# A change to a kernel

A Trainium2 kernel in raw Bass for eight cores. Each change is traced through the code before it is run; then its result is given, and at the end why.

## The reference

~~~python
import jax, jax.numpy as jnp
from jax import lax
import numpy as np
D_MODEL = 1024
BATCH = 32
SEQ = 256
DEPTH = 1
DEC_BATCH = 8
DEC_SEQ = 4096
PAST_LEN = 512
GRID_W = 64
D_RNN = 1024
RNN_HEADS = 16
RNN_HEAD_DIM = D_RNN // RNN_HEADS
CONV_W = 4
CONV_LEFT = 2
LRU_C = 8.0
D_GMLP = 1024
GMLP_GROUPS = 8
GMLP_GROUP_DIM = D_GMLP // GMLP_GROUPS
CHUNK = 128
D_FF = 2816
N_MOD = 9
EPS = 1e-6
IN_COLS = 2 * D_RNN + 2 * D_GMLP + 2 * D_MODEL
IN_SPLITS = (D_RNN, 2 * D_RNN, 2 * D_RNN + D_GMLP, 2 * D_RNN + 2 * D_GMLP,
             2 * D_RNN + 2 * D_GMLP + D_MODEL)
kernel_name = "hybrid_rglru_gmlp_diffusion_step"
def rms_norm(x, g):
    xf = x.astype(jnp.float32)
    y = xf * lax.rsqrt(jnp.mean(xf * xf, axis=-1, keepdims=True) + EPS)
    return (y * g.astype(jnp.float32)).astype(x.dtype)
def modulate(x, g, shift, scale):
    return rms_norm(x, g) * (1 + scale) + shift
def grid_pos_embed(n_tokens, dtype):
    rows = n_tokens // GRID_W
    t = jnp.arange(rows * GRID_W)
    r = (t // GRID_W).astype(jnp.float32)
    col = (t % GRID_W).astype(jnp.float32)
    q = D_MODEL // 4
    freqs = 1.0 / (10000.0 ** (jnp.arange(q, dtype=jnp.float32) / q))
    ang_r = r[:, None] * freqs
    ang_c = col[:, None] * freqs
    pe = jnp.concatenate([jnp.sin(ang_r), jnp.cos(ang_r), jnp.sin(ang_c), jnp.cos(ang_c)], axis=-1)
    return pe.astype(dtype)
def swiglu(x, w_gate, w_up, w_down):
    return (jax.nn.silu(x @ w_gate) * (x @ w_up)) @ w_down
def centred_dwconv(x, w, b):
    T = x.shape[1]
    xp = jnp.pad(x, ((0, 0), (CONV_LEFT, CONV_W - 1 - CONV_LEFT), (0, 0)))
    out = xp[:, 0:T] * w[0]
    for k in range(1, CONV_W):
        out = out + xp[:, k:k + T] * w[k]
    return out + b
def _lru_combine(lhs, rhs):
    a1, b1 = lhs
    a2, b2 = rhs
    return a1 * a2, a2 * b1 + b2
def rg_lru(x, h0, w_r, b_r, w_i, b_i, lam, reverse):
    B, T, _ = x.shape
    xh = x.reshape(B, T, RNN_HEADS, RNN_HEAD_DIM)
    r = jax.nn.sigmoid(jnp.einsum('bthi,hij->bthj', xh, w_r).reshape(B, T, D_RNN) + b_r)
    i = jax.nn.sigmoid(jnp.einsum('bthi,hij->bthj', xh, w_i).reshape(B, T, D_RNN) + b_i)
    log_a = (LRU_C * r.astype(jnp.float32)) * jax.nn.log_sigmoid(lam.astype(jnp.float32))
    a = jnp.exp(log_a)
    mult = jnp.sqrt(jnp.maximum(-jnp.expm1(2.0 * log_a), 0.0))
    bx = mult * (i * x).astype(jnp.float32)
    a_cum, b_cum = lax.associative_scan(_lru_combine, (a, bx), reverse=reverse, axis=1)
    h = a_cum * h0[:, None].astype(jnp.float32) + b_cum
    return h.astype(x.dtype)
def chunk_gmlp(u, v, g_v, w_s, b_s):
    B, T, _ = v.shape
    n = T // CHUNK
    vn = rms_norm(v, g_v).reshape(B, n, CHUNK, GMLP_GROUPS, GMLP_GROUP_DIM)
    mixed = jnp.einsum('gpq,bnqgc->bnpgc', w_s, vn) + b_s.T[None, None, :, :, None]
    return u * mixed.reshape(B, T, D_GMLP)
def mixer(h, h0_f, h0_b, p):
    z = h @ p['w_in']
    xr, gr, u, v, ga, gb = jnp.split(z, IN_SPLITS, axis=-1)
    xr = centred_dwconv(xr, p['conv_w'], p['conv_b'])
    hf = rg_lru(xr, h0_f, p['w_r'][0], p['b_r'][0], p['w_i'][0], p['b_i'][0], p['lam'][0], False)
    hb = rg_lru(xr, h0_b, p['w_r'][1], p['b_r'][1], p['w_i'][1], p['b_i'][1], p['lam'][1], True)
    y_rnn = jax.nn.gelu(gr) * (hf + hb)
    y_g = chunk_gmlp(jax.nn.gelu(u), jax.nn.gelu(v), p['gmlp_norm'], p['w_s'], p['b_s'])
    merged = jax.nn.sigmoid(ga) * (y_rnn @ p['w_br']) + jax.nn.sigmoid(gb) * (y_g @ p['w_bg'])
    return merged @ p['w_out'], hf[:, -1], hb[:, 0]
def trunk_layer(x, cond, h0_f, h0_b, p):
    m = (jax.nn.silu(cond) @ p['w_mod'] + p['b_mod']).reshape(cond.shape[0], N_MOD, 1, D_MODEL)
    sh1, sc1, g1 = m[:, 0], m[:, 1], m[:, 2]
    sh2, sc2, g2 = m[:, 3], m[:, 4], m[:, 5]
    sh3, sc3, g3 = m[:, 6], m[:, 7], m[:, 8]
    x = x + 0.5 * g1 * swiglu(modulate(x, p['norm1'], sh1, sc1), p['ff1_gate'], p['ff1_up'], p['ff1_down'])
    y, hf, hb = mixer(modulate(x, p['norm2'], sh2, sc2), h0_f, h0_b, p)
    x = x + g2 * y
    x = x + 0.5 * g3 * swiglu(modulate(x, p['norm3'], sh3, sc3), p['ff2_gate'], p['ff2_up'], p['ff2_down'])
    return x, hf, hb
def setup_inputs(seed: int = 0) -> dict:
    key = jax.random.key(seed)
    ks = jax.random.split(key, 40)
    nrm = lambda k, shape, s: jax.random.normal(k, shape, jnp.float32) * s
    gain = lambda k, shape: 1.0 + 0.02 * jax.random.normal(k, shape, jnp.float32)
    L = DEPTH
    a0 = jax.random.uniform(ks[18], (L, 2, D_RNN), jnp.float32, 0.9, 0.999)
    return {
        "x_prompt": nrm(ks[0], (BATCH, SEQ, D_MODEL), 1.0),
        "x_sample": nrm(ks[1], (DEC_BATCH, DEC_SEQ, D_MODEL), 1.0),
        "state_rnn_fwd": nrm(ks[2], (DEC_BATCH, DEPTH, D_RNN), 1.0),
        "state_rnn_bwd": nrm(ks[3], (DEC_BATCH, DEPTH, D_RNN), 1.0),
        "c": nrm(ks[4], (DEC_BATCH, D_MODEL), 1.0),
        "c_ctx": nrm(ks[5], (D_MODEL,), 1.0),
        "w_mod": nrm(ks[6], (L, D_MODEL, N_MOD * D_MODEL), D_MODEL ** -0.5),
        "b_mod": nrm(ks[7], (L, N_MOD * D_MODEL), 0.02),
        "norm1": gain(ks[8], (L, D_MODEL)),
        "norm2": gain(ks[9], (L, D_MODEL)),
        "norm3": gain(ks[10], (L, D_MODEL)),
        "ff1_gate": nrm(ks[11], (L, D_MODEL, D_FF), D_MODEL ** -0.5),
        "ff1_up": nrm(ks[12], (L, D_MODEL, D_FF), D_MODEL ** -0.5),
        "ff1_down": nrm(ks[13], (L, D_FF, D_MODEL), D_FF ** -0.5),
        "w_in": nrm(ks[14], (L, D_MODEL, IN_COLS), D_MODEL ** -0.5),
        "conv_w": nrm(ks[15], (L, CONV_W, D_RNN), CONV_W ** -0.5),
        "conv_b": nrm(ks[16], (L, D_RNN), 0.02),
        "w_r": nrm(ks[17], (L, 2, RNN_HEADS, RNN_HEAD_DIM, RNN_HEAD_DIM), RNN_HEAD_DIM ** -0.5),
        "b_r": nrm(ks[19], (L, 2, D_RNN), 0.02),
        "w_i": nrm(ks[20], (L, 2, RNN_HEADS, RNN_HEAD_DIM, RNN_HEAD_DIM), RNN_HEAD_DIM ** -0.5),
        "b_i": nrm(ks[21], (L, 2, D_RNN), 0.02),
        "lam": jnp.log(a0 / (1.0 - a0)),
        "gmlp_norm": gain(ks[22], (L, D_GMLP)),
        "w_s": nrm(ks[23], (L, GMLP_GROUPS, CHUNK, CHUNK), CHUNK ** -0.5),
        "b_s": gain(ks[24], (L, GMLP_GROUPS, CHUNK)),
        "w_br": nrm(ks[25], (L, D_RNN, D_MODEL), D_RNN ** -0.5),
        "w_bg": nrm(ks[26], (L, D_GMLP, D_MODEL), D_GMLP ** -0.5),
        "w_out": nrm(ks[27], (L, D_MODEL, D_MODEL), D_MODEL ** -0.5),
        "ff2_gate": nrm(ks[28], (L, D_MODEL, D_FF), D_MODEL ** -0.5),
        "ff2_up": nrm(ks[29], (L, D_MODEL, D_FF), D_MODEL ** -0.5),
        "ff2_down": nrm(ks[30], (L, D_FF, D_MODEL), D_FF ** -0.5),
        "norm_f": gain(ks[31], (D_MODEL,)),
    }
def reference(x_prompt, x_sample, state_rnn_fwd, state_rnn_bwd, c, c_ctx,
              w_mod, b_mod, norm1, norm2, norm3, ff1_gate, ff1_up, ff1_down,
              w_in, conv_w, conv_b, w_r, b_r, w_i, b_i, lam, gmlp_norm, w_s, b_s,
              w_br, w_bg, w_out, ff2_gate, ff2_up, ff2_down, norm_f):
    def layer_params(l):
        return dict(w_mod=w_mod[l], b_mod=b_mod[l], norm1=norm1[l], norm2=norm2[l], norm3=norm3[l],
                    ff1_gate=ff1_gate[l], ff1_up=ff1_up[l], ff1_down=ff1_down[l],
                    w_in=w_in[l], conv_w=conv_w[l], conv_b=conv_b[l],
                    w_r=w_r[l], b_r=b_r[l], w_i=w_i[l], b_i=b_i[l], lam=lam[l],
                    gmlp_norm=gmlp_norm[l], w_s=w_s[l], b_s=b_s[l],
                    w_br=w_br[l], w_bg=w_bg[l], w_out=w_out[l],
                    ff2_gate=ff2_gate[l], ff2_up=ff2_up[l], ff2_down=ff2_down[l])
    xc = x_prompt
    zeros = jnp.zeros((x_prompt.shape[0], D_RNN), x_prompt.dtype)
    st_f, st_b = [], []
    for l in range(DEPTH):
        xc, hf, hb = trunk_layer(xc, c_ctx[None], zeros, zeros, layer_params(l))
        st_f.append(hf)
        st_b.append(hb)
    y_prompt = rms_norm(xc, norm_f)
    new_state_rnn_fwd = jnp.stack(st_f, axis=1)
    new_state_rnn_bwd = jnp.stack(st_b, axis=1)
    xs = x_sample + grid_pos_embed(x_sample.shape[1], x_sample.dtype)[None]
    for l in range(DEPTH):
        xs, _, _ = trunk_layer(xs, c, state_rnn_fwd[:, l], state_rnn_bwd[:, l], layer_params(l))
    y_sample = rms_norm(xs, norm_f)
    return (y_prompt, y_sample, new_state_rnn_fwd, new_state_rnn_bwd)
~~~

## The kernel

This version passes the check below. Parts that the changes do not touch are left out, as marked.

~~~python
import contextlib
import math
import numpy as np
import concourse.bass as bass
import concourse.mybir as mybir
from concourse.bass_utils import run_bass_kernel_spmd
F32 = mybir.dt.float32
BF16 = mybir.dt.bfloat16
I32 = mybir.dt.int32
AF = mybir.ActivationFunctionType
ALU = mybir.AluOpType
D = 1024
DFF = 2816
NJ = DFF // 128
# ... lines 15 to 21 stand in the diff
R_CW, R_CB, R_BR, R_BI, R_LAM, R_SF, R_SB = 128, 160, 168, 184, 200, 216, 224
class Lazy:
    def __init__(self, vb, f):
        self.vb = vb
        self.f = f
    def get(self):
        return self.f(self.vb.b)
# ... lines 29 to 34 left out
def res(x):
    return x.get() if isinstance(x, Lazy) else x
class Prog:
    ENG = ("pe", "act", "dve", "pool", "sp")
# ... lines 39 to 46 left out
    def add(self, eng, emit, reads=(), writes=(), dma=False, dur=0.1, tbl=None, cost=0.0, vbs=()):
# ... lines 48 to 83 left out
        self.ops.append(dict(eng=eng, emit=emit, dma=dma, deps=deps, dur=dur, tbl=tbl, cost=cost, vbs=vbs, t=self.now, i=i,
                             grp=g, first=g is not None and self.first))
    def schedule(self, nbanks, lat, pe_lat, dma_lat, switch, bias):
# ... lines 87 to 108 left out
        def at(e, i):
# ... lines 110 to 127 left out
        while len(order) < n:
# ... lines 129 to 146 left out
            t0, e = best
# ... lines 148 to 166 left out
            dur = op["dur"]
# ... lines 168 to 183 left out
            if op["dma"]:
                st = max(end, dma_free)
# ... lines 186 to 210 left out
    def build(self, nc, stack, dma_ring):
# ... lines 212 to 227 left out
        for i, op in enumerate(ops):
# ... lines 229 to 231 left out
            for d in sorted(op["deps"], reverse=True):
# ... lines 233 to 243 left out
                waits.append(d)
# ... lines 245 to 304 left out
def build_nc():
    nc = bass.Bass("TRN2", target_bir_lowering=False)
    P = Prog()
    def din(name, shape):
        return nc.dram_tensor(name, list(shape), F32, kind="ExternalInput").ap()
    def dout(name, shape):
        return nc.dram_tensor(name, list(shape), F32, kind="ExternalOutput").ap()
    def dscr(name, shape, dt):
        return nc.dram_tensor(name, list(shape), dt, kind="Internal").ap()
# ... lines 314 to 323 left out
              "wv": (2, 4096), "wu": (2, 4096), "f1": (4, 4096), "f2": (4, 4096), "wo": (2, 4096),
              "gu2": (11, 4096), "wd2": (8, 2816)}
    WSRC = {k: din("w_" + k, [n, 128, m]) for k, (n, m) in PIECES.items()}
    WSCR = {k: dscr("s_" + k, [n, 128, m], BF16) for k, (n, m) in PIECES.items() if k != "mod"}
    XA = dscr("XA", [NT, 128, 4096], F32)
# ... lines 329 to 334 stand in the diff
    with contextlib.ExitStack() as top:
        INFO = {}
        cur = [16640]
        def al(name, shape, dt, at=None):
            n = int(np.prod(shape[1:])) * (2 if dt == BF16 else 4)
            off = cur[0] if at is None else at
            if at is None:
                cur[0] += (n + GR - 1) // GR * GR
            h = nc.alloc_sbuf_tensor_at(name, list(shape), dt, offset=off)
            INFO[h[:].name] = (off, 2 if dt == BF16 else 4)
            return h
        PS = top.enter_context(nc.psum_tensor("PS", [128, 8, 512], F32))
        psname = PS[:].name
        def keys(ap):
            if isinstance(ap, Lazy):
                return [("vb", ap.vb.i)]
            st = ap.ap
            row = st[0][0]
            lo = hi = ap.offset % row
            for step, n in st[1:]:
                d = step * (n - 1)
# ... lines 356 to 361 left out
        def ks(*aps):
            out = []
            for a in aps:
                if a is not None and not isinstance(a, (int, float)):
                    out.extend(keys(a))
            return out
        def vbs(*aps):
# ... lines 369 to 379 left out
        def bank(v):
            return Lazy(v, lambda b: PS[:, b, :])
        def bankc(v, lo, hi):
            return Lazy(v, lambda b: PS[:, b, lo:hi])
        def mm(out, pairs, rd, start=True, stop=True, claim=(), before=None):
            def emit(e):
# ... lines 386 to 394 left out
        def act(out, in_, func, bias=None, scale=None, accum=None, claim=()):
            def emit(e):
                kw = {}
                if bias is not None:
                    kw["bias"] = bias
                if scale is not None:
                    kw["scale"] = scale
                if accum is not None:
                    kw["accum_out"] = accum
                return e.activation(out=out, in_=res(in_), func=func, **kw)
            P.add("act", emit, ks(in_, bias, scale), ks(out, accum, *claim), dur=0.17 + 0.00085 * cols(out) + (0.1 if bias is not None else 0.0),
                  tbl=TSET[func], vbs=vbs(in_))
        def tt(eng, out, in0, in1, op):
            P.add(eng, lambda e: e.tensor_tensor(out=out, in0=res(in0), in1=res(in1), op=op), ks(in0, in1), ks(out),
                  dur=0.15 + 0.00104 * cols(out), vbs=vbs(in0, in1))
        def ts(eng, out, in0, s1, s2, op0, op1=None):
            if op1 is None:
                P.add(eng, lambda e: e.tensor_scalar(out=out, in0=res(in0), scalar1=s1, scalar2=None, op0=op0), ks(in0, s1), ks(out),
                      dur=0.15 + 0.0008 * cols(out), vbs=vbs(in0))
            else:
                P.add(eng, lambda e: e.tensor_scalar(out=out, in0=res(in0), scalar1=s1, scalar2=s2, op0=op0, op1=op1),
                      ks(in0, s1, s2), ks(out), dur=0.15 + 0.0008 * cols(out), vbs=vbs(in0))
        def stt(out, in0, scalar, in1, op0, op1):
            P.add("dve", lambda e: e.scalar_tensor_tensor(out=out, in0=res(in0), scalar=scalar, in1=res(in1), op0=op0, op1=op1),
                  ks(in0, scalar, in1), ks(out), dur=0.18 + 0.0011 * cols(out), vbs=vbs(in0, in1))
        def cp(eng, out, in_):
            P.add(eng, lambda e: e.tensor_copy(out=out, in_=res(in_)), ks(in_), ks(out), dur=0.12 + 0.0005 * cols(out), vbs=vbs(in_))
        def memset(eng, ap, val):
            P.add(eng, lambda e: e.memset(ap, val), (), ks(ap), dur=0.1 + 0.0005 * cols(ap))
        ISSUE = {"sp": 0.08, "act": 0.08, "pool": 0.9}
        def dcost(ap, scale):
            sz = 2 if ap.dtype == BF16 else 4
            n = 1
            for _, m in ap.ap:
                n *= m
# ... lines 430 to 436 stand in the diff
        XM = al("XM", [128, 8, 512], BF16)
        HM = al("HM", [128, 8, 512], BF16)
        YG = al("YG", [128, 8, 512], BF16)
        ZB = al("ZB", [128, 8, 512], BF16)
        SQ = al("SQ", [128, 8, 512], BF16)
        NW = 4
        WR = [al("WR%d" % i, [128, 4096], BF16) for i in range(NW)]
        off = lambda t: INFO[t[:].name][0]
        hoff = [cur[0], cur[0] + NJ * 1024]
        H = [al("H%d" % i, [128, NJ, 512], BF16) for i in range(2)]
        M2 = [al("M2%d" % i, [128, 8, 512], F32, at=hoff[i]) for i in range(2)]
        VN = [al("VN%d" % i, [128, 4, D], BF16, at=hoff[i]) for i in range(2)]
        UT = [al("UT%d" % i, [128, 512], F32, at=hoff[0] + 8192 + 2048 * i) for i in range(4)]
        soff = cur[0]
        cur[0] = soff + 25344
        class Pool:
            def __init__(self, tag, spec):
                self.r = {}
                for nm, (n, cols, dt, at) in spec.items():
                    sz = cols * (2 if dt == BF16 else 4)
                    self.r[nm] = [al("%s%s%d" % (tag, nm, i), [128, cols], dt, at=at + sz * i) for i in range(n)]
                self.i = {nm: 0 for nm in spec}
            def get(self, nm):
                i = self.i[nm]
                self.i[nm] = i + 1
                return self.r[nm][i % len(self.r[nm])]
        o = hoff[1]
        PF = Pool("F", {"TH": (8, 520, F32, o), "TI": (8, 520, F32, o + 16640), "BB": (3, 520, F32, o + 33280),
                        "XC": (3, 520, F32, o + 39520), "XCB": (2, 528, BF16, o + 45760), "HF": (3, 512, F32, o + 39520)})
        assert o + 47872 <= cur[0]
# ... lines 467 to 479 stand in the diff
        NTMP = 4
        TMP = [al("TMP%d" % i, [128, 512], F32) for i in range(NTMP)]
        BD = al("BD", [128, 2, 2, 8, 128], BF16)
        GVB = al("GVB", [128, D], F32)
        WST = al("WST", [128, 8, 128], BF16)
        BSH = al("BSH", [2, 8, 128], BF16)
# ... lines 486 to 494 left out
        ONES = al("ONES", [128, 128], BF16)
# ... lines 496 to 510 left out
        def temp():
            t = TMP[tcnt[0] % NTMP]
            tcnt[0] += 1
            return t
# ... lines 515 to 523 left out
        def piece(kind, idx, first=False):
# ... lines 525 to 543 left out
        def mod_group(i, slots=None, stage=None):
            b = nb()
            for h in range(2):
# ... lines 547 to 560 left out
                def emit(e, w=w, h=h):
# ... lines 562 to 577 left out
        def norm_sq(xg, hh):
            act(SQ[:, 4 * hh:4 * hh + 4, :], xg[:, 4 * hh:4 * hh + 4, :], AF.Square)
        def norm_mm():
            b = nb()
            mm(bank(b), [(ONES[:], SQ[:, m, :]) for m in range(8)], [SQ[:], ONES[:]])
            return b
        rcnt = [0]
        def norm_rs(b, rs):
            rcnt[0] += 1
            P.grp, P.first = ("R", rcnt[0]), True
            act(rs[:], bank(b), AF.Ln, bias=EPSC[:, 0:1], scale=1.0 / D)
            P.first = False
            act(rs[:], rs[:], AF.Exp, scale=-0.5)
            P.grp = None
        def norm_apply(t, xg, k, rs, out, m, tm=None):
            c_ = cond(t)
            tm = temp() if tm is None else tm
            stt(tm[:], xg[:, m, :], NS[:, c_, k, m:m + 1], rs[:], ALU.mult, ALU.mult)
            act(out[:, m, :], tm[:], AF.Identity, bias=sh_ap(c_, k, m))
        def pos_add(t, xg, m):
            if t >= 8:
                return
            v = xg[:, m, :].rearrange("p (a b) -> p a b", b=64)
            if m < 4:
                tv = TAB[:, m, 8 * t:8 * t + 8].unsqueeze(2).broadcast_to([128, 8, 64])
            else:
                tv = TAB[:, m - 4, :].unsqueeze(1).broadcast_to([128, 8, 64])
            tt("dve", v, v, tv, ALU.add)
        def ff_gu(which, tiles, first):
            hold = {}
            def step(j):
# ... lines 609 to 612 left out
                for (xm, h) in tiles:
# ... lines 614 to 617 left out
                    for (b, a) in ((bg, 0), (bu, 1)):
                        mm(bank(b), [(wv[:, a, kc, jj * 128:(jj + 1) * 128], xm[:, kc, :]) for kc in range(8)], [w[:], xm[:]],
                           claim=(sg[:],) if a == 0 else (), before=bg if a == 1 else None)
# ... lines 621 to 623 left out
        def ff_d(which, tiles, first):
            def step(m):
                w = piece("wd%d" % which, m, first)
                for (t, xg, h) in tiles:
                    b = nb()
                    cut = NJ - 3 if m == 0 else NJ
                    mm(bank(b), [(w[:, j * 128:(j + 1) * 128], h[:, j, :]) for j in range(cut)],
                       [w[:, 0:2816], h[:, 0:cut, :]], stop=(cut == NJ))
                    if cut < NJ:
                        mm(bank(b), [(w[:, j * 128:(j + 1) * 128], h[:, j, :]) for j in range(cut, NJ)],
                           [w[:, 0:2816], h[:, cut:NJ, :]], start=False)
                    stt(xg[:, m, :], bank(b), GH[:, cond(t), 0 if which == 1 else 2, m:m + 1], xg[:, m, :], ALU.mult, ALU.add)
            return [(4.75 * len(tiles), lambda m=m: step(m)) for m in range(8)]
# ... lines 637 to 644 left out
        def wx_slice(pl, c, first):
            sl = pl.get("WX")
            i, q = c // 4, c % 4
            src = slice(q * 1024, (q + 1) * 1024)
            if first:
                ld("pool", sl[:], WSRC["wx"][i][:, src], cast=True)
                st("sp", WSCR["wx"][i][:, src], sl[:], [("W", "wx", i, q)])
            else:
                ld("sp", sl[:], WSCR["wx"][i][:, src], [("W", "wx", i, q)])
            return sl, 0
        def conv(pl, p, c, hm, w, o, jobs):
            b = nb()
            xc = pl.get("XC")
            xcb = pl.get("XCB")
            mm(bank(b), [(w[:, o + kc * 128:o + (kc + 1) * 128], hm[:, kc, :]) for kc in range(8)], [w[:, o:o + 1024], hm[:]],
               claim=(xc[:, 0:512],))
            W = width(p)
            tap = lambda k: vt(R_CW + 8 * k + c)
            if p < 8:
# ... lines 664 to 666 left out
                for k in (2, 1, 0):
                    n0 = 3 - k
                    stt(xc[:, n0:512], bankc(b, 0, 512 - n0), tap(k), xc[:, n0:512], ALU.mult, ALU.add)
                    if p == 7 and k < 2:
                        stt(xc[:, 512:513], bankc(b, 510 + k - 1, 510 + k), tap(k), xc[:, 512:513], ALU.mult, ALU.add)
                    if p > 0:
                        stt(xc[:, 0:n0], XRC[:, c, k:3], tap(k), xc[:, 0:n0], ALU.mult, ALU.add)
                if p < 7:
                    cp("dve", XRC[:, c, 0:3], bankc(b, 509, 512))
            else:
                act(xc[:, 0:512], bank(b), AF.Identity, bias=vt(R_CB + c), scale=tap(2))
                x3 = xc[:, 0:512].rearrange("p (s l) -> p s l", l=256)
                for k, lo, hi in ((1, 1, 256), (0, 2, 256), (3, 0, 255)):
                    stt(x3[:, :, lo:hi], Lazy(b, lambda q, k=k, lo=lo, hi=hi: PS[:, q, :].rearrange("p (s l) -> p s l", l=256)[:, :, lo + k - 2:hi + k - 2]),
                        tap(k), x3[:, :, lo:hi], ALU.mult, ALU.add)
            act(xcb[:, 0:W], xc[:, 0:W], AF.Copy)
            jobs[(p, c)] = (xc, xcb)
        def gate(pl, p, c, d, xcv, jobs, s0=0, W=512):
            xc, xcb = xcv
            dc = 8 * d + c
            th = pl.get("TH")
            ti = pl.get("TI")
            spans = [(0, 512)] + ([(512, 513)] if W > 512 else [])
            for lo, hi in spans:
# ... lines 691 to 697 stand in the diff
            W = j["W"]
            stt(j["ti"][:, 0:W], j["ti"][:, 0:W], 1.0, j["xc"], ALU.add, ALU.mult)
        def ex1(pl, j, g):
            W, dc = j["W"], j["dc"]
            A = j["th"][:, 0:W]
            j["bb"] = pl.get("BB")
            P.grp, P.first = g, True
            act(A, A, AF.Exp, bias=L4[:, dc:dc + 1], scale=L4[:, dc:dc + 1], claim=(j["bb"][:, 0:W],))
            P.grp, P.first = None, False
            j["g"] = g
            stt(j["bb"][:, 0:W], A, 0.99999994, A, ALU.min, ALU.mult)
        def ex2(j):
            B = j["bb"][:, 0:j["W"]]
            P.grp = j["g"]
            act(B, B, AF.Ln, bias=ONEC[:, 0:1], scale=-1.0)
            P.grp = None
        def ex3(j):
            B = j["bb"][:, 0:j["W"]]
            P.grp = j["g"]
            act(B, B, AF.Exp, bias=LNH[:, 0:1], scale=0.5)
            P.grp = None
        def bx(j):
            W = j["W"]
            tt("dve", j["bb"][:, 0:W], j["bb"][:, 0:W], j["ti"][:, 0:W], ALU.mult)
# ... lines 722 to 724 left out
        def scan_f(p, c, j):
            bb, A, W, h = j["bb"], j["th"], j["W"], j["ti"]
            if p < 8:
                s0 = 1 if p == 0 else 0
# ... lines 729 to 737 left out
        def scan_b(p, c, j):
            bb, A, h = j["bb"], j["th"], j["ti"]
            if p < 8:
                init = vt(R_SB + c) if p == 7 else CAR[:, 1, c:c + 1]
                scan(h[:, 0:512][:, ::-1], A[:, 0:512][:, ::-1], bb[:, 0:512][:, ::-1], init)
                if p > 0:
                    cp("dve", CAR[:, 1, c:c + 1], h[:, 0:1])
            else:
                for s_ in range(2):
                    q = slice(256 * s_, 256 * s_ + 256)
                    scan(h[:, q][:, ::-1], A[:, q][:, ::-1], bb[:, q][:, ::-1], 0.0)
                cp("dve", STB[:, 2 * (p - 8):2 * (p - 8) + 2, c], h[:, 0:512].rearrange("p (s l) -> p s l", l=256)[:, :, 0])
        def yr(c, jb, hf, g):
            bb = jb["ti"][:, 0:512]
            tt("dve", bb, bb, hf, ALU.add)
            tt("dve", g[:, c, :], g[:, c, :], bb, ALU.mult)
        clock = [0.0]
        def weave(main, sides):
# ... lines 756 to 758 left out
            t0 = clock[0]
# ... lines 760 to 773 left out
        tk8 = lambda t: t[:].rearrange("p a b -> p (a b)")
        def ld_x(t, xg, r=()):
            ld("sp", tk8(xg), xin[t], r)
        def st_xa(eng, t, xg):
            st(eng, XA[t], tk8(xg), [("XA", t)])
# ... lines 779 to 782 left out
        def ld_hm(t):
            ld("sp", tk8(HM), HMS[t], [("HM", t)])
        def norm_sides(t, k, xg, rs, out, tq0, tq1, tm, ta, da, own=True):
            r = [] if tq0 is None else [(tq0, lambda: norm_sq(xg, 0))]
            r += [(tq1, lambda: norm_sq(xg, 1)), (tm, lambda: norm_rs(norm_mm(), rs))]
            for m in range(8):
                r.append((ta + da * m, lambda m=m: norm_apply(t, xg, k, rs, out, m, SQT[m % 4] if own else None)))
            return r
        def final_sides(t, xg, rs, tq0, tq1, tm, ta, da):
            def yf(m):
                stt(xg[:, m, :], xg[:, m, :], VT[:, R_NF + m:R_NF + m + 1], rs[:], ALU.mult, ALU.mult)
            r = [(tq0, lambda: norm_sq(xg, 0)), (tq1, lambda: norm_sq(xg, 1)), (tm, lambda: norm_rs(norm_mm(), rs))]
            for m in range(8):
                r.append((ta + da * m, lambda m=m: yf(m)))
            for q in range(4 if t == 0 else 1):
                n = 2 if t == 0 else 8
                r.append((ta + da * (q * n + n - 0.5), lambda q=q, n=n: st("sp" if t == 0 else "pool", yout[t][:, q * n * 512:(q + 1) * n * 512],
                                                                           xg[:, q * n:(q + 1) * n, :].rearrange("p a b -> p (a b)"), [("Y", t, q)])))
            return r
        def TC(t, i, hm, yg, gg, xg):
            return dict(t=t, vn=VN[i], m2=M2[i], hm=hm, yg=yg, gg=gg, xg=xg)
        def gr_steps(Ts, first):
            held = {}
            def step(T, c):
                if c not in held:
                    held[c] = held[c + 1] = held[c + 2] = held[c + 3] = piece("wg", c // 4, first)
                w = held[c]
                o = (c % 4) * 1024
                b = nb()
# ... lines 812 to 818 stand in the diff
                if "w" not in held:
                    held["w"] = [piece("wv", 0, first), piece("wv", 1, first)]
                hm, vn = T["hm"], T["vn"]
                gvs = []
                r = 4 * (T["t"] % 2) + n
# ... lines 824 to 830 stand in the diff
                    act(vn[:, n, h * 512:(h + 1) * 512], gv[:], AF.Square, accum=SSV[:, 2 * r + h:2 * r + h + 1])
                    gvs.append(gv)
                tt("dve", RSV[:, r:r + 1], SSV[:, 2 * r:2 * r + 1], SSV[:, 2 * r + 1:2 * r + 2], ALU.add)
                ts("dve", RSV[:, r:r + 1], RSV[:, r:r + 1], 1.0 / D, EPS, ALU.mult, ALU.add)
                tt("pool", RSV[:, r:r + 1], RSV[:, r:r + 1], NEGH[:, 0:1], ALU.pow)
                for h in range(2):
                    stt(vn[:, n, h * 512:(h + 1) * 512], gvs[h][:], RSV[:, r:r + 1], GVB[:, h * 512:(h + 1) * 512], ALU.mult, ALU.mult)
            return [(3.5, lambda T=T, n=n: step(T, n)) for n in range(4) for T in Ts]
        def u_steps(Ts, first):
            held = {}
            gu = {}
            lag = 3 if len(Ts) == 1 else 1
            def um(T, g):
                if g % 4 == 0 and (g, "w") not in held:
                    held["w"] = piece("wu", g // 4, first)
                    held[(g, "w")] = 1
                w = held["w"]
                o = (g % 4) * 1024
# ... lines 849 to 854 stand in the diff
                b = nb()
                vn = T["vn"]
                def emit(e):
                    e.matmul(PS[:, b.b, :].rearrange("p (a b) -> p a b", b=128), lhsT=ONES[0:2, :],
                             rhs=BSH[0:2, g, :].unsqueeze(1).broadcast_to([2, 4, 128]), start=True, stop=False)
                    ins = None
                    for n in range(4):
# ... lines 862 to 868 stand in the diff
                    for T in Ts:
                        um(T, g)
                if 0 <= g - lag < 8:
                    for T in Ts:
                        mix(T, g - lag)
            return [(2.4 * len(Ts), lambda g=g: step(g)) for g in range(8 + lag)]
        def f_steps(loop, Ts, first):
            held = {}
            kind = "f1" if loop == 1 else "f2"
            def step(T, f):
                if f % 2 == 0 and f not in held:
                    held[f] = held[f + 1] = piece(kind, f // 2, first)
                w = held[f]
                hm, m2 = T["hm"], T["m2"]
# ... lines 883 to 885 left out
                ta = temp()
                mm(bank(bg), [(w[:, o + kc * 128:o + (kc + 1) * 128], hm[:, kc, :]) for kc in range(8)], [w[:], hm[:]], claim=(ta[:],))
# ... lines 888 to 898 left out
        def out_steps(Ts, first):
            held = {}
            def step(T, m):
                if m % 4 == 0 and m not in held:
                    held[m] = held[m + 1] = held[m + 2] = held[m + 3] = piece("wo", m // 4, first)
                w = held[m]
                xg = T["xg"]
                o = (m % 4) * 1024
                b = nb()
                mg = T["yg"]
                mm(bank(b), [(w[:, o + kc * 128:o + (kc + 1) * 128], mg[:, kc, :]) for kc in range(8)], [w[:], mg[:]])
                stt(xg[:, m, :], bank(b), GH[:, cond(T["t"]), 1, m:m + 1], xg[:, m, :], ALU.mult, ALU.add)
# ... lines 911 to 930 left out
        for nm, at in (("0", off(BD)), ("1", off(GVB)), ("2", soff + 16384), ("3", off(HM))):
            STQ.append(al("STQ" + nm, [128, 2048], F32, at=at))
        P.now = 6.0
# ... lines 934 to 968 left out
        P.now = 6.0
        for m in range(8):
            norm_apply(9, XG[1], 0, RS[1], YG, m, SQT[m % 4])
        def bsh():
            ld("sp", GVB[0:1, :], bs_d[:, :])
            hi = BSH[0:1, :, :].rearrange("o g p -> o (g p)")
            cp("dve", hi, GVB[0:1, :])
            lo = TMP[0]
            lob = al("BSLO", [1, D], BF16, at=INFO[lo[:].name][0])
            tt("dve", lob[:], GVB[0:1, :], hi, ALU.subtract)
            st("sp", BSHS[0:1, :], hi, ["BSHS0"])
            st("sp", BSHS[1:2, :], lob[:], ["BSHS1"])
        def consts():
            ld("sp", BSH[:].rearrange("o g p -> o (g p)"), BSHS[:, :], ["BSHS0", "BSHS1"])
            ld("sp", GVB[:], gvb_d[:, :])
            ld("pool", WST[:].rearrange("p g q -> p (g q)"), wst_d[:, :])
            for d in range(2):
                ld("pool", BD[:, d].rearrange("p a c n -> p (a c n)"), bd_d[d])
        T8 = TC(8, 0, HM, YG, ZB, XG[1])
        T9 = TC(9, 1, XM, SQ, G9, XG[0])
        sides = [(60, lambda: ld_x(0, XGT, ks(H[1][:, 7, :]))),
                 (45, lambda: mod_group(2)), (100, lambda: mod_group(3)), (140, lambda: mod_group(4))]
# ... lines 991 to 1028 stand in the diff
        def c_e1(k):
            for j in jobs(k):
                ex1(PC, j, ("C", k))
        def c_e2(k):
            for j in jobs(k):
# ... lines 1034 to 1067 stand in the diff
        ld_xa(8, XG[1])
        main = f_steps(2, Ts, True) + out_steps(Ts, True)
# ... lines 1070 to 1095 stand in the diff
                        slot = held["w"] = WR[wcnt[0] % NW]
                        wcnt[0] += 1
                        ld("sp", slot[:], WSCR["wx"][c // 4], wx_keys(c // 4))
                    conv(PF, p, c, HM, held["w"], (c % 4) * 1024, J)
                    a, n, s0 = win(p)
                    st("pool", XCS[c][:, a:a + n], J[(p, c)][0][:, s0:s0 + n], [("XC", c, p)])
                def fscan(p, c):
                    j = J[(p, c, 0)]
                    bx(j)
                    scan_f(p, c, j)
                    a, n, s0 = win(p)
                    st("pool", HFS[c][:, a:a + n], j["ti"][:, s0:s0 + n], [("HF", c, p)])
                def fe1(p, c):
                    j = J[(p, c, 0)]
                    ex1(PF, j, (p, GF(p, c), 0 if (p, c, 1) not in J else 1))
                    ex2(j)
                    ex3(j)
                for c in range(8):
                    t0 = 19 + 5.6 * c
                    sides += [(t0, lambda p=p, c=c, held=held: fconv(p, c, held)),
# ... lines 1116 to 1129 left out
        Ts = {t: TC(t, 0, HM, YG, ZB, XG[(7 - t) % 2]) for t in range(8)}
# ... lines 1131 to 1134 left out
        sides = norm_sides(7, 1, XG[1], RS[1], HM, None, 0.1, 7, 8, 1.4)
# ... lines 1136 to 1161 left out
        for c in range(8):
            t0 = 36 + 22 * c
# ... lines 1164 to 1173 left out
        HFB = {}
        def b_ldxc(p, c):
            xc = PF.get("XC")
            xcb = PF.get("XCB")
# ... lines 1178 to 1182 left out
        def b_ldhf(p, c):
            hf = HFB[c] = PF.get("HF")
# ... lines 1185 to 1188 left out
        def b_gate(p, c):
            xc, xcb = J[(p, c)]
# ... lines 1191 to 1202 left out
        for A in range(7, -1, -1):
            xg = Ts[A]["xg"]
            main = ff_gu(2, [(XM, H[0])], False) + ff_d(2, [(A, xg, H[0])], False)
            sides = final_sides(A, xg, RS[0], 100, 114, 118, 121, 2.4)
            if A >= 1:
                B = A - 1
                T = Ts[B]
                main += f_steps(1, [T], False) + f_steps(2, [T], False) + out_steps([T], False)
                for c in range(8):
                    t0 = 6 + 8.3 * c
# ... lines 1213 to 1226 left out
def make_in_maps(inputs):
# ... lines 1228 to 1244 left out
    def gu(wg, wu):
# ... lines 1246 to 1269 left out
    for kind, nm in enumerate(("w_r", "w_i")):
# ... lines 1271 to 1317 left out
~~~

## The check

Each version is built for the chip and then run in the instruction-level simulator with its race detector on. The run must end, and the outputs must be finite and agree with the reference within bounds. A version can fail by a data race, a semaphore race, a deadlock, NaN or inf, wrong values, a read of memory that it has not written, or a refusal by the build. The simulator fills memory that was never written with NaN and refuses most reads of bytes that still belong to an earlier tile.

## Change 1, to the kernel above

~~~diff
--- before.py
+++ after.py
@@ -15,7 +15,7 @@
 NT = 10
 EPS = 1e-6
 GR = 32
-DMABW = 270000.0
+DMABW = 320000.0
 SWITCH_BIAS = 6.0
 PE_LAT = 0.15
 R_C0, R_C1, R_BMOD, R_N1, R_N2, R_N3, R_NF = 0, 8, 16, 88, 96, 104, 112
@@ -329,6 +329,8 @@
     HMS = dscr("HMS", [NT, 128, 4096], BF16)
     XCS = dscr("XCS", [8, 128, 5120], F32)
     HFS = dscr("HFS", [8, 128, 5120], F32)
+    XC2 = dscr("XC2", [2, 8, 128, 512], F32)
+    HF2 = dscr("HF2", [2, 8, 128, 512], F32)
     XB = dscr("XB", [2, 128, 4096], F32)
     XM3 = dscr("XM3", [3, 128, 4096], BF16)
     BSHS = dscr("BSHS", [2, D], BF16)
@@ -430,7 +432,7 @@
             return n * sz * scale / DMABW
         def ld(eng, out, in_, r=(), cast=False):
             P.add(eng, lambda e: e.dma_start(out=out, in_=in_), list(r), ks(out), dma=True, dur=ISSUE[eng],
-                  cost=dcost(out, 2.6 if cast else 1.0))
+                  cost=dcost(out, 2.0 if cast else 1.0))
         def st(eng, out, in_, w=()):
             P.add(eng, lambda e: e.dma_start(out=out, in_=in_), ks(in_), list(w), dma=True, dur=ISSUE[eng], cost=dcost(in_, 1.0))
         XG = [al("XG%d" % i, [128, 8, 512], F32) for i in range(2)]
@@ -467,13 +469,13 @@
         sq = off(SQ)
         PD = Pool("D", {"TH": (4, 520, F32, soff), "TI": (4, 520, F32, soff + 8320), "BB": (3, 520, F32, soff + 16640),
                         "XC": (2, 520, F32, sq), "XCB": (2, 528, BF16, sq + 4160), "WX": (1, 1024, BF16, soff + 22912)})
-        x0, x1 = off(XG[0]), off(XG[1])
+        x0 = off(XG[0])
+        P0 = Pool("Z", {"TH": (6, 520, F32, o), "TI": (6, 520, F32, o + 12480), "BB": (3, 520, F32, o + 24960),
+                        "XC": (3, 520, F32, o + 31200), "XCB": (2, 528, BF16, o + 37440), "WX": (4, 1024, BF16, o + 39552)})
+        assert o + 47744 <= cur[0]
         PC = Pool("C", {"TH": (4, 520, F32, soff), "TI": (4, 520, F32, soff + 8320), "BB": (4, 520, F32, soff + 16640),
-                        "XC": (3, 520, F32, x0 + 8192), "XCB": (1, 528, BF16, x0 + 14432), "WX": (3, 1024, BF16, hoff[1] + 16384)})
-        PC.r["XC"].append(al("CXC3", [128, 520], F32, at=hoff[0] + 16384))
-        PC.r["WX"].append(al("CWX3", [128, 1024], BF16, at=hoff[0] + 18464))
-        PC.r["XCB"].append(al("CXCB1", [128, 528], BF16, at=hoff[0] + 20512))
-        PC.r["XCB"] += [al("CXCB%d" % (2 + i), [128, 528], BF16, at=x1 + 1056 * i) for i in range(2)]
+                        "XC": (3, 512, F32, hoff[0] + 16384), "HF": (8, 512, F32, off(XG[1])), "XCB": (4, 512, BF16, x0 + 8192)})
+        PC.r["XC"] += [al("CXC%d" % (3 + i), [128, 512], F32, at=(hoff[1] + 16384, x0 + 12288)[i // 3] + 2048 * (i % 3)) for i in range(5)]
         G9 = al("G9", [128, 8, 512], BF16, at=x0)
         XGT = al("XGT", [128, 8, 512], F32, at=soff)
         RS = [al("RS%d" % i, [128, 512], F32) for i in range(2)]
@@ -691,7 +693,7 @@
                 for kind, dst, hb in ((0, th, HBR), (1, ti, HBI)):
                     b = nb()
                     mm(bankc(b, 0, hi - lo), [(BD[:, d, kind, c, :], xcb[:, s0 + lo:s0 + hi])],
-                       [BD[:, d, kind, c, :], xcb[:, s0 + lo:s0 + hi]])
+                       [BD[:, d, kind, c, :], xcb[:, s0 + lo:s0 + hi]], claim=(dst[:, lo:hi],))
                     act(dst[:, lo:hi], bankc(b, 0, hi - lo), AF.Tanh, bias=hb[:, dc:dc + 1], scale=0.5)
             jobs[(p, c, d)] = dict(th=th, ti=ti, W=W, xc=xc[:, s0:s0 + W], dc=dc)
         def ix(j):
@@ -812,7 +814,8 @@
                 hm = T["hm"]
                 mm(bank(b), [(w[:, o + kc * 128:o + (kc + 1) * 128], hm[:, kc, :]) for kc in range(8)], [w[:], hm[:]])
                 act(T["gg"][:, c, :], bank(b), AF.Gelu_apprx_tanh)
-            return [(1.75, lambda T=T, c=c: step(T, c)) for T in Ts for c in range(8)]
+            return [(1.75, lambda T=T, c=c: step(T, c)) for c in range(8) for T in Ts]
+        vcnt = [-1]
         def v_steps(Ts, first):
             held = {}
             def step(T, n):
@@ -824,7 +827,8 @@
                 for h in range(2):
                     w = held["w"][h]
                     b = nb()
-                    gv = temp()
+                    vcnt[0] += 1
+                    gv = temp() if vcnt[0] % 4 < 2 else UT[vcnt[0] // 4 % 2 * 2 + vcnt[0] % 2]
                     mm(bank(b), [(hm[:, kc, n * 128:(n + 1) * 128], w[:, kc * 512:(kc + 1) * 512]) for kc in range(8)],
                        [hm[:], w[:]], claim=(gv[:],))
                     act(gv[:], bank(b), AF.Gelu_apprx_tanh)
@@ -849,6 +853,7 @@
                 b = nb()
                 hm = T["hm"]
                 t = gu[(T["t"], g)] = UT[(g * len(Ts) + Ts.index(T)) % 4]
+                gu[(T["t"], g, "b")] = b
                 mm(bank(b), [(w[:, o + kc * 128:o + (kc + 1) * 128], hm[:, kc, :]) for kc in range(8)], [w[:], hm[:]], claim=(t[:],))
                 act(t[:], bank(b), AF.Gelu_apprx_tanh)
             def mix(T, g):
@@ -862,7 +867,7 @@
                         ins = e.matmul(PS[:, b.b, n * 128:(n + 1) * 128], lhsT=vn[:, n, g * 128:(g + 1) * 128],
                                        rhs=WST[:, g, :], start=False, stop=(n == 3))
                     return ins
-                P.add("pe", emit, ks(ONES[:], BSH[:], WST[:], vn[:]), ks(bank(b)), dur=0.5, vbs=(b,))
+                P.add("pe", emit, ks(ONES[:], BSH[:], WST[:], vn[:]) + [("vo", gu[(T["t"], g, "b")].i)], ks(bank(b)), dur=0.5, vbs=(b,))
                 tt("dve", T["yg"][:, g, :], gu[(T["t"], g)][:], bank(b), ALU.mult)
             def step(g):
                 if g < 8:
@@ -991,38 +996,86 @@
         for m in range(8):
             sides.append((90 + 2 * m, lambda m=m: pos_add(0, XGT, m)))
         sides += norm_sides(0, 0, XGT, RS[0], ZB, 108, 112, 118, 122, 3)
-        sides.append((150, lambda: st("sp", XM3[2], tk8(ZB), [("XM3", 2)])))
         sides += [(205, lambda: norm_sq(XG[0], 0))]
         weave(ff_gu(1, [(XM, H[0]), (YG, H[1])], True) + ff_d(1, [(8, XG[0], H[0]), (9, XG[1], H[1])], True), sides)
         STQ.clear()
         bsh()
         consts()
-        norm_sq(XG[0], 1)
-        norm_rs(norm_mm(), RS[0])
+        J = {}
+        WXH = {}
+        TT = (8, 9)
+        HMX = {8: HM, 9: XM}
+        def n2(t, xg, hm):
+            rs = RS[t - 8]
+            if t == 9:
+                norm_sq(xg, 0)
+            norm_sq(xg, 1)
+            norm_rs(norm_mm(), rs)
+            for m in range(8):
+                norm_apply(t, xg, 1, rs, hm, m)
+            st_xa("sp", t, xg)
+        def z_front(c):
+            WXH[c] = wx_slice(P0, c, True)
+            for t in TT:
+                w, o = WXH[c]
+                conv(P0, t, c, HMX[t], w, o, J)
+                st("pool", XC2[t - 8, c], J[(t, c)][0][:, 0:512], [("XC2", t, c)])
+        def z_gates(c):
+            for t in TT:
+                gate(P0, t, c, 0, J[(t, c)], J)
+        def z_ix(c):
+            for t in TT:
+                ix(J[(t, c, 0)])
+        def z_e(c):
+            js = [J[(t, c, 0)] for t in TT]
+            for j in js:
+                ex1(P0, j, ("Z", c))
+            for j in js:
+                ex2(j)
+            for j in js:
+                ex3(j)
+        def z_scan(c):
+            for t in TT:
+                j = J[(t, c, 0)]
+                bx(j)
+                scan_f(t, c, j)
+                st("pool", HF2[t - 8, c], j["ti"][:, 0:512], [("HF2", t, c)])
+        def n1_sides(t, xg, tl, out=XM):
+            r = [(tl, lambda: ld_x(t, xg))]
+            for m in range(8):
+                r.append((50 + 1.4 * m, lambda m=m: pos_add(t, xg, m)))
+            r += norm_sides(t, 0, xg, RS[0], out, 62, 66, 70, 77, 2.2)
+            return r
+        sides = [(0.2, lambda: n2(8, XG[0], HM)), (6, lambda: n2(9, XG[1], XM)), (26, lambda: ld_x(0, XG[1]))]
         for m in range(8):
-            norm_apply(8, XG[0], 1, RS[0], HM, m)
-        st_xa("sp", 8, XG[0])
-        J = {}
-        def GF(p, c):
-            return c // 2
-        WXH = {}
-        def c_front(k):
-            T = (T8, T9)[k % 2]
-            for c in (2 * (k // 2), 2 * (k // 2) + 1):
-                if k % 2 == 0:
-                    WXH[c] = wx_slice(PC, c, True)
-                w, o = WXH[c]
-                conv(PC, T["t"], c, T["hm"], w, o, J)
+            sides.append((44 + 2 * m, lambda m=m: pos_add(0, XG[1], m)))
+        for c in range(8):
+            t0 = 17 + 11 * c
+            sides += [(t0, lambda c=c: z_front(c)), (t0 + 8, lambda c=c: z_gates(c)), (t0 + 13, lambda c=c: z_ix(c)),
+                      (t0 + 15, lambda c=c: z_e(c)), (t0 + 19, lambda c=c: z_scan(c))]
+        sides += n1_sides(1, XG[0], 24, YG)
+        sides += [(96, lambda: st("sp", XM3[2], tk8(YG), [("XM3", 2)]))]
+        sides += [(45, lambda: mod_group(5)), (85, lambda: mod_group(6))]
+        sides.append((101, lambda: norm_sq(XG[1], 0)))
+        weave(ff_gu(1, [(ZB, H[0])], False) + ff_d(1, [(0, XG[1], H[0])], False), sides)
         def kk(k):
             return 8 + k % 2, (2 * (k // 2), 2 * (k // 2) + 1)
+        def c_front(k):
+            t, cs = kk(k)
+            for c in cs:
+                xc = PC.get("XC")
+                xcb = PC.get("XCB")
+                ld("pool", xc[:], XC2[t - 8, c], [("XC2", t, c)])
+                J[(t, c)] = (xc, xcb)
         def c_gates(k):
             t, cs = kk(k)
-            for d in range(2):
-                for c in cs:
-                    gate(PC, t, c, d, J[(t, c)], J)
+            for c in cs:
+                xc, xcb = J[(t, c)]
+                act(xcb[:], xc[:], AF.Copy)
+                gate(PC, t, c, 1, J[(t, c)], J)
         def jobs(k):
             t, cs = kk(k)
-            return [J[(t, c, d)] for d in range(2) for c in cs]
+            return [J[(t, c, 1)] for c in cs]
         def c_ix(k):
             for j in jobs(k):
                 ix(j)
@@ -1034,34 +1087,28 @@
                 ex2(j)
             for j in jobs(k):
                 ex3(j)
+        CHF = {}
+        def c_hf(k):
+            t, cs = kk(k)
+            for c in cs:
+                hf = CHF[(t, c)] = PC.get("HF")
+                ld("pool", hf[:], HF2[t - 8, c], [("HF2", t, c)])
         def c_scan(k):
             t, cs = kk(k)
             for j in jobs(k):
                 bx(j)
             for c in cs:
-                scan_f(t, c, J[(t, c, 0)])
+                scan_b(t, c, J[(t, c, 1)])
             for c in cs:
-                scan_b(t, c, J[(t, c, 1)])
-        def c_yr(k):
-            t, cs = kk(k)
-            for c in cs:
-                yr(c, J[(t, c, 1)], J[(t, c, 0)]["ti"][:, 0:512], (T8, T9)[k % 2]["gg"])
-        def n9():
-            norm_sq(XG[1], 0)
-            norm_sq(XG[1], 1)
-            norm_rs(norm_mm(), RS[1])
-            for m in range(8):
-                norm_apply(9, XG[1], 1, RS[1], XM, m)
-            st_xa("sp", 9, XG[1])
-        sides = [(2, n9), (1, lambda: c_front(0)), (9, lambda: c_gates(0)), (13, lambda: c_ix(0))]
-        for c in range(8):
-            t0 = 17 + 22 * c
-            sides += [(t0, lambda c=c: c_e1(c)), (t0 + 3.5, lambda c=c: c_e2(c)), (t0 + 9, lambda c=c: c_scan(c)),
-                      (t0 + 12, lambda c=c: c_yr(c))]
-            if c < 7:
-                sides += [(t0 + 3, lambda c=c: c_front(c + 1)), (t0 + 13, lambda c=c: c_gates(c + 1)),
-                          (t0 + 18, lambda c=c: c_ix(c + 1))]
-        sides += [(100, lambda: mod_group(5)), (150, lambda: mod_group(6)), (180, lambda: mod_group(7))]
+                yr(c, J[(t, c, 1)], CHF[(t, c)][:], (T8, T9)[k % 2]["gg"])
+        sides = [(0.5, lambda: st_xa("pool", 0, XG[1]))]
+        sides += norm_sides(0, 1, XG[1], RS[0], YG, None, 0.1, 5, 6, 1.4, False)
+        sides += [(18, lambda: st("pool", HMS[0], tk8(YG), [("HM", 0)]))]
+        for k in range(8):
+            t0 = 4 + 17 * k
+            sides += [(t0 - 36, lambda k=k: c_front(k)), (t0, lambda k=k: c_gates(k)), (t0 + 4, lambda k=k: c_ix(k)),
+                      (t0 + 6, lambda k=k: c_e1(k)), (t0 + 9, lambda k=k: c_e2(k)), (max(t0 - 20, 17.2), lambda k=k: c_hf(k)), (t0 + 14, lambda k=k: c_scan(k))]
+        sides += [(40, lambda: mod_group(7))]
         Ts = [T8, T9]
         main = gr_steps(Ts, True) + v_steps(Ts, True) + u_steps(Ts, True) + f_steps(1, Ts, True)
         weave(main, sides)
@@ -1070,26 +1117,23 @@
         sides = [(56.5, lambda: ld_xa(9, XG[0])), (56.6, lambda: ld("sp", tk8(XM), XM3[2], [("XM3", 2)]))]
         sides += [(72, lambda: st("pool", XB[0], tk8(XG[1]), [("XB", 0)]))]
         weave(main, sides)
-        def n1_sides(t, xg, tl):
-            r = [(tl, lambda: ld_x(t, xg))]
-            for m in range(8):
-                r.append((50 + 1.4 * m, lambda m=m: pos_add(t, xg, m)))
-            r += norm_sides(t, 0, xg, RS[0], XM, 62, 66, 70, 77, 2.2)
-            return r
-        for A in range(8):
+        def GF(p, c):
+            return c // 2
+        for A in range(1, 8):
             xg = XG[A % 2]
             xo = XG[1 - A % 2]
             p = A - 1
             main = ff_gu(1, [(XM, H[0])], False) + ff_d(1, [(A, xg, H[0])], False)
-            if A == 0:
-                sides = norm_sides(8, 2, XG[1], RS[0], HM, 0.1, 0.2, 4, 6, 1.2, False) + norm_sides(9, 2, XG[0], RS[1], ZB, 4.1, 4.2, 8, 16, 1.2)
-                sides += [(17, lambda: st("pool", XM3[0], tk8(HM), [("XM3", 0)])), (26, lambda: st("pool", XM3[1], tk8(ZB), [("XM3", 1)])), (0.1, lambda: st("pool", XB[1], tk8(XG[0]), [("XB", 1)])),
-                          (28, lambda: ld_x(0, XG[0]))]
+            if A == 1:
+                sides = norm_sides(8, 2, XG[1], RS[0], YG, 0.1, 0.2, 4, 6, 1.2, False) + norm_sides(9, 2, XG[0], RS[1], ZB, 4.1, 4.2, 8, 16, 1.2)
+                sides += [(17, lambda: st("pool", XM3[0], tk8(YG), [("XM3", 0)])), (26, lambda: st("pool", XM3[1], tk8(ZB), [("XM3", 1)])), (0.1, lambda: st("pool", XB[1], tk8(XG[0]), [("XB", 1)])),
+                          (0.05, lambda: ld_hm(0)), (28, lambda: ld_x(1, XG[1]))]
                 for m in range(8):
-                    sides.append((40 + 1.2 * m, lambda m=m: pos_add(0, XG[0], m)))
+                    sides.append((40 + 1.2 * m, lambda m=m: pos_add(1, XG[1], m)))
             else:
                 sides = norm_sides(p, 1, xo, RS[1], HM, None, 0.1, 5, 6, 1.4)
                 sides += [(0.2, lambda p=p, xo=xo: st_xa("pool", p, xo)), (18, lambda p=p: st_hm(p, HM))]
+            if A >= 1:
                 held = {}
                 def fconv(p, c, held):
                     if c % 4 == 0:
~~~

### Trace

1. Hunks in order.
   - `DMABW` and the cast factor feed `dcost` only.
   - DRAM scratch `XC2` and `HF2`, each [2,8,128,512] F32, is new.
   - Pool `P0` is laid over `hoff[1]` and the `soff` area. `PC` gets 8 `XC`, 8 `HF` on `XG[1]` and 4 `XCB`.
   - `gate` gains `claim=(dst[:, lo:hi],)`.
   - `gr_steps` swaps its loop order. `v_steps` takes half its `gv` from `UT`.
   - `mix` gains a read key `("vo", ...)`.
   - The forward pass of tiles 8 and 9 moves into a new weave beside tile 0's first FFN (`z_front`, `z_gates`, `z_ix`, `z_e`, `z_scan`).
   - The backward pass is rebuilt from `XC2` and `HF2` (`c_front`, `c_gates`, `c_hf`, `c_scan`).
   - The loop over A starts at 1. Tile 8's third norm goes to `YG`, and `ld_hm(0)` is added.

2. Space. Before H, `cur` is 16640 + 32768 (XG) + 40960 (five bf16 buffers) + 32768 (WR) = 123136. So hoff[0]=123136, hoff[1]=145664, soff=168192, and `cur` becomes 193536.
   - `P0` holds TH 12480, TI to 24960, BB to 31200, XC to 37440, XCB to 39552, WX to 47744. The end is 193408, below 193536, so the assert holds.
   - `PC` XC slots 0-2 end at hoff[0]+22528, slots 3-5 at hoff[1]+22528, and slots 6-7 at x0+16384. XCB covers x0+8192..12288, beside G9's first 8192 bytes. These do not overlap.

3. Are the new scratch reads preceded by writes? `z_front` does `st("pool", XC2[t - 8, c], ..., [("XC2", t, c)])`, and `c_front` reads with that same key in a later weave. `z_scan` writes `("HF2", t, c)`, and `c_hf` reads it. The shapes are all [128,512] F32. The keys order the DMAs through recorded dependencies, so no read is early.

4. The new weave's big buffers.
   - `n2(8)` at 0.2 writes HM, and `n2(9)` at 6 writes XM, while main reads ZB.
   - `ld_x(1, XG[0])` at 24 follows `n2(8)`, and `ld_x(0, XG[1])` at 26 follows `n2(9)` and its store.
   - YG gets tile 1's norm at 77 to 92.4 and is stored to `XM3[2]` at 96. Later `XM3[2]` is loaded into XM for A=1, which matches.
   - `norm_sq(XG[1], 0)` at 101 comes after tile 1's norm has finished with its square scratch.
   Nothing here loses data by the printed times.

5. The `P0` slots, by hand. `Pool.get` returns `self.r[nm][i % len(self.r[nm])]` and keeps no record of who still uses a slot. `"XC": (3, 520, F32, o + 31200)` gives three slots. `conv` calls `pl.get("XC")` once per tile, so each `z_front(c)` takes two.
   - z_front(0), at t0=17: tile 8 takes XC[0], tile 9 takes XC[1].
   - z_front(1), at 28: tile 8 takes XC[2], tile 9 takes XC[0].
   - z_front(2), at 39: tile 8 takes XC[1], tile 9 takes XC[2].
   The question is whether channel c is finished with its XC when z_front(c+1) is recorded.

6. Readers of `xc`. In `z_front` the readers of the finished `xc` are the copy to `xcb` and the `XC2` store, both recorded at once. `gate` keeps `xc=xc[:, s0:s0 + W]` in the job, and `ix` reads it: `stt(j["ti"][:, 0:W], j["ti"][:, 0:W], 1.0, j["xc"], ALU.add, ALU.mult)`. `z_ix(c)` is listed at `t0 + 13`, while z_front(c+1) is at `t0 + 11`.
   - c=0: front(1) is at 28 and ix(0) at 30. Before ix(0), `conv(P0, 9, 1, ...)` has written XC[0]. ix(0) of tile 8 then multiplies tile 8's input gate for channel block 0 by tile 9's convolution output for block 1.
   - c=1: job (8,1) holds XC[2]. front(2) at 39 writes XC[2] for (9,2), and ix(1) runs at 41.
   - c=6: t0=83. Its tile 8 slot is i=12, so XC[0]. front(7) at 94 takes i=14 (XC[2]) and i=15 (XC[0]), before ix(6) at 96.
   - c=7 has no successor and stays right.
   So tile 8 is hit for c=0..6, while tile 9's slot survives each time.

7. Could something undo this? Dependencies from `P.add` follow recorded order. The overwrite waits for the old readers, and `ix`, recorded later, waits for the overwrite, so the access is ordered and no race appears. The body of `weave` is partly left out. The side lists are written out of time order (`(96, ...)` before `(45, ...)`), and the times mean something only if entries are taken by time. On that reading 28 precedes 30. The replaced code had `c_ix(0)` at 13 and `c_front(1)` at 20, so its multiply came before the next fronts.

8. The other `P0` tags. XCB has 2 slots, and gates(c) at t0+8 precede front(c+1) at t0+11. TH and TI have 6 slots at two per c: gates(c+1) at t0+19 and gates(c+2) at t0+30 are within three generations, and scan(c) is at t0+19. BB has 3 slots, and z_e(c+1) at t0+26 follows scan(c). WX has 4 slots. Only XC is short.

9. The backward weave. XC has 8 slots at two per k, with front 36 ahead of a period of 17. front(k+4) comes at t0+32, past ix(k) at t0+4. TH and TI have 4 slots: gates(k+2) is at t0+34 and scan(k) at t0+14. HF has 8 slots. Its first load at 17.2 follows the last `norm_apply` read of XG[1] at 15.8. `HMS[0]` is stored from YG at 18, before `u_steps` writes YG after 56.

10. `v_steps` with `UT`. vcnt 2,3 take UT[0],UT[1] and vcnt 6,7 take UT[2],UT[3]. They sit at hoff[0]+8192 and up, above VN[0], and are consumed within the step. Operands remain SBUF F32 for ACT and DVE. The claims and the `("vo", ...)` key only add ordering. How the scheduler treats them is in omitted lines, and nothing printed closes a cycle.

11. Effect of step 6. `bx` uses the wrong `ti`, and `scan_f(8, c, ...)` the `bb` made from it, so hf of tile 8 is wrong in seven of eight channel blocks. That tile's prompt sequences feed `new_state_rnn_fwd` and, through `HF2` and `yr`, `y_prompt`. The numbers stay finite, because the slot holds valid convolution outputs of ordinary size, and they are unrelated to the right ones.

12. Weighing. The fault in steps 5 and 6 holds on every schedule once the sides are recorded by time. No race, unwritten read or build refusal was found ahead of it. The forecast is finite but wrong outputs for tile 8. The remaining doubt is in the unseen `weave` lines.

Verdict before the run: it gives wrong values (chance of passing: 8 in 100).

### Result

The version gave wrong values.

~~~text
output 0 (32, 256, 1024): relative error 2.975e-01 (under 2e-2 is asked for); farthest at (20, 242, 478): -2.5649144649505615 for 3.5625782012939453
output 1 (8, 4096, 1024): relative error 4.750e-03 (under 2e-2 is asked for); farthest at (6, 1805, 141): -0.5979555249214172 for -0.6714051365852356
output 2 (32, 1, 1024): relative error 9.226e-01 (under 2e-2 is asked for); farthest at (13, 0, 297): 17.433032989501953 for 1.3478714227676392
output 3 (32, 1, 1024): relative error 2.848e-03 (under 2e-2 is asked for); farthest at (22, 0, 101): 8.161225318908691 for 8.19990348815918
~~~

## Trying a fix

Step 6 found it. Output 2, (13, 0, 297), wrong at 9.226e-01, is sequence 1 of core 3 and block 2, inside tile 8's overwritten blocks; output 0's 20 is tile 8 too. `z_ix(c)` must be recorded before `z_front(c+1)`; `P0` lacks room for another `XC` slot.

~~~diff
--- before.py
+++ after.py
@@ -1052,5 +1052,5 @@
         for c in range(8):
             t0 = 17 + 11 * c
-            sides += [(t0, lambda c=c: z_front(c)), (t0 + 8, lambda c=c: z_gates(c)), (t0 + 13, lambda c=c: z_ix(c)),
+            sides += [(t0, lambda c=c: z_front(c)), (t0 + 8, lambda c=c: z_gates(c)), (t0 + 10, lambda c=c: z_ix(c)),
                       (t0 + 15, lambda c=c: z_e(c)), (t0 + 19, lambda c=c: z_scan(c))]
         sides += n1_sides(1, XG[0], 24, YG)
~~~

With `z_ix(c)` at `t0 + 10`, it follows `z_gates(c)` at `t0 + 8` and precedes the next front at `t0 + 11`, so all readers of both `XC` slots are recorded before reuse. No address or slot count changes. The other `P0` tags and the backward weave keep their margins. The risk is a second fault below tile 8's large error, or `weave` treating close times otherwise than in time order; both look small. Chance of passing: 90 in 100.

The patched version passed the check.

The run confirms that recording `z_ix(c)` at `t0 + 10` is enough in the simulator; the patched version was not run on a chip. It cures the fault: all of `ix`'s reads come before the wrapping `get`, and no slot, overlap or other part of the change is given up. That index 13 is sequence 1 of core 3, and that index 20 of output 0 lies in tile 8, rest on the left-out lines of `make_in_maps`, so both are likely only.

## Why change 1 failed

The rule comes from the code: `get` hands out `self.r[nm][i % len(self.r[nm])]` with no lifetime, so the last read of a slot's value, also one through a job record, must be recorded before the first write that follows the `get` that wraps onto that slot. The replaced code was protected twice: `PC` had four `XC` slots (three and the appended `CXC3`) with two taken per `c_front`, and `c_ix(k)` was timed before `c_front(k + 1)`. A chip would compute the same wrong numbers (not run), since the wrong value is in the program's own order.

The trace in hindsight. The forecast was right, and step 6 decided it with step 5's slot count. Step 7 rested on the left-out body of `weave` and of `P.add`; wrong values without a race, and a repair that only moves a time, support that reading. The bad outputs 0 and 2 beside good outputs 1 and 3 agree with step 11. The pass of the patched version also settles, for the simulator, the doubts of steps 8 to 10 about the other slots and the claims. The trace named no second fault, and none showed.

To carry over. When work is moved into a rotating pool whose `get` tracks no lifetime, count slots taken per stage and compare the last read of each slot (here `j["xc"]` in `ix`, held in a job record) with the recorded time of the first write after the `get` that wraps onto it (here in `conv`, directly after its `get`). Dependency tracking by recorded order will make such a reuse orderly, not right.
